# Transformer decoder layer with modulation, differential attention and an MLP

A Trainium2 kernel in raw Bass, and a series of changes to it. Each change is traced through the code, then its result is given.

The kernel runs five phases in turn: modulation and normalization, the QKV projection, attention, output mixing and a chunked MLP. Each phase has its own SBUF and PSUM tensors and one hand-written program per engine, ordered by semaphores. In `attend`, a loop over eight heads walks 16 query blocks per head: the tensor engine forms `scores` in `ps_s`, the vector engine adds the bias into `sc`, the scalar engine exponentiates, and the vector engine combines the two maps. The tensor engine then transposes each group of up to 512 keys into a bank of `ps_t`, the scalar engine copies it to `p_hi`, and the vector engine (even groups) or GPSIMD (odd groups) writes the remainder to `p_lo`, which `pv` multiplies by the values. The sync engine gives some semaphores an initial credit, so a wait on a count can refer to work one or two buffers back.

## The inputs

The reference program's inputs, by name, type and shape:

~~~text
x: float32 [1, 2048, 1024]
c: float32 [1, 1024]
rel_bias: float32 [32, 16]
w_ada: float32 [1, 1024, 6144]
b_ada: float32 [1, 6144]
norm_mix: float32 [1, 1024]
norm_mlp: float32 [1, 1024]
mlp_w1: float32 [1, 1024, 4096]
mlp_w2: float32 [1, 4096, 1024]
da_w_qkv: float32 [1, 1024, 3072]
da_w_o: float32 [1, 1024, 1024]
da_q_gain: float32 [1, 64]
da_k_gain: float32 [1, 64]
da_lam_q1: float32 [1, 64]
da_lam_k1: float32 [1, 64]
da_lam_q2: float32 [1, 64]
da_lam_k2: float32 [1, 64]
da_sub_gain: float32 [1, 128]
lru_w_in: float32 [0, 1024, 2048]
lru_conv_w: float32 [0, 4, 1024]
lru_conv_b: float32 [0, 1024]
lru_w_x: float32 [0, 4, 256, 256]
lru_b_x: float32 [0, 1024]
lru_w_a: float32 [0, 4, 256, 256]
lru_b_a: float32 [0, 1024]
lru_a_param: float32 [0, 1024]
lru_w_out: float32 [0, 1024, 1024]
dil_w_qkv: float32 [0, 1024, 9216]
dil_w_o: float32 [0, 1024, 1024]
dil_q_gain: float32 [0, 64]
dil_k_gain: float32 [0, 64]
~~~

## The kernel

This version passes the check below. Parts that the changes do not touch are left out, as marked.

~~~python
import math
from contextlib import ExitStack
import concourse.bass as bass
import numpy as np
from concourse import mybir
F32 = mybir.dt.float32
F32R = mybir.dt.float32r
ALU = mybir.AluOpType
ACT = mybir.ActivationFunctionType
AX_X = mybir.AxisListType.X
P = 128
D = 1024
S = 2048
F = 4 * D
DB = D // P
TB = S // P
HD = 64
HEADS = D // (2 * HD)
BANK = 512
SUPER = S // BANK
EPS = 1e-6
LAMBDA_INIT = 0.8 - 0.6 * math.exp(-0.3 * 0)
BUCKETS = 32
REL_MAX = 2048
MASK = 1e30
DIAG = S + P
FAR = 3.0e38
# ... lines 28 to 37 left out
class Scratch:
    def __init__(self, nc):
        def dram(name, shape):
            return nc.dram_tensor(name, shape, F32, kind="Internal").ap()
# ... lines 42 to 52 left out
def f32(ap):
    return ap.bitcast(F32)
def settle(eng, passed):
    eng.sem_inc(passed, 1)
class Persist:
    def __init__(self, nc, ctx):
        def sb(name, shape, dt=F32):
            return ctx.enter_context(nc.sbuf_tensor(name, shape, dt))
# ... lines 61 to 67 left out
        self.passed = ctx.enter_context(nc.semaphore("passed"))
def modulate(nc, ins, keep, scr, ht_hi, ht_lo):
    ADA_N = 512
    CHUNKS = 6 * D // ADA_N
    CJ = ADA_N // P
    with ExitStack() as ctx:
        def sb(name, shape, dt=F32):
            return ctx.enter_context(nc.sbuf_tensor(name, shape, dt))
        def pb(name, shape):
            return ctx.enter_context(nc.psum_tensor(name, shape, F32))
        def sem(name):
            return ctx.enter_context(nc.semaphore(name))
# ... lines 80 to 120 left out
        SMALL = 17
        ada_v = ins["w_ada"][0].rearrange("(b p) n -> p b n", p=P)
        x_v = ins["x"][0].rearrange("(t p) d -> p t d", p=P)
        with nc.Block() as block:
            @block.sync
            def _(sp):
                with nc.allow_non_contiguous_dma(reason="columns of small vectors"):
                    col = lambda a: a.rearrange("(b p) -> p b", p=P)
                    loads = [(ccol[:, 0, :], col(ins["c"][0])), (bcol[:], col(ins["b_ada"][0])),
                             (ncol[:, 0, :], col(ins["norm_mix"][0])), (ncol[:, 1, :], col(ins["norm_mlp"][0])),
                             (keep.sub_gain[:], col(ins["da_sub_gain"][0]))]
                    for half in range(2):
                        at = slice(half * HD, half * HD + HD)
                        for g, name in ((0, "da_q_gain"), (1, "da_q_gain"), (2, "da_k_gain"), (3, "da_k_gain")):
                            loads.append((keep.qk_gain[at, g:g + 1], ins[name][0].rearrange("(p b) -> p b", b=1)))
                    for n, name in enumerate(("da_lam_q1", "da_lam_k1", "da_lam_q2", "da_lam_k2")):
                        loads.append((lam[:, n, :], ins[name].to_broadcast([P, HD])))
                    assert len(loads) == SMALL
                    for to, src in loads:
                        sp.dma_start(to, src).then_inc(small_in, 16)
                sp.dma_start(rel[0:BUCKETS, :], ins["rel_bias"]).then_inc(small_in, 16)
                sp.dma_start(hot[:], ins["buckets"]).then_inc(small_in, 16)
                for n in range(CHUNKS):
                    if n >= 2:
                        sp.wait_ge(mod_part, n - 1)
                    sp.dma_start(ada[:, n % 2], ada_v[:, :, n * ADA_N:(n + 1) * ADA_N]).then_inc(ada_in[n % 2], 16)
                sp.wait_ge(row_ok, -(-DIAG // BANK))
                sp.dma_start(scr.bias_row, row[:]).then_inc(row_out, 16)
                sp.wait_ge(row_out, 16)
                for m in range(2 * HEADS):
                    sp.dma_start(scr.bias_skew[m].rearrange("(p y) -> p y", p=P)[:, 0:DIAG],
                                 scr.bias_row[m:m + 1, :].to_broadcast([P, DIAG])).then_inc(skew_out, 16)
                sp.wait_ge(skew_out, 16 * 2 * HEADS)
            @block.gpsimd
            def _(pool):
                nc.gpsimd.memset(keep.ident[:], 0.0).then_inc(pool_ok, 1)
                pool.wait_ge(pool_ok, 1)
                nc.gpsimd.affine_select(out=keep.ident[:], in_=keep.ident[:], compare_op=ALU.not_equal, fill=1.0,
                                        base=0, pattern=[[-1, P]], channel_multiplier=1).then_inc(ident_ok, 1)
# ... lines 160 to 245 left out
            def _(pe):
                def ada_chunk(n):
                    pe.wait_ge(ada_in[n % 2], 16 * (n // 2 + 1))
                    for j in range(CJ):
                        for b in range(DB):
                            mm = nc.tensor.matmul(ps_mod[:, n * CJ + j:n * CJ + j + 1], ada[:, n % 2, b, j * P:(j + 1) * P],
                                                  ccol[:, 0, b:b + 1], start=(b == 0), stop=(b == DB - 1))
                    mm.then_inc(mod_part, 1)
                def transposes(g):
                    pe.wait_ge(x_n, 4 * g + 4)
                    for d in range(DB):
                        n = DB * g + d
                        if n >= 4:
                            pe.wait_ge(h_f, n - 3)
                        for t in range(4):
                            mm = nc.tensor.transpose(ps_t[n % 4][:, t * P:(t + 1) * P], xg[:, t, d * P:(d + 1) * P],
                                                     keep.ident[:])
                        mm.then_inc(x_t, 1)
                pe.wait_ge(rel_ok, 1)
                pe.wait_ge(silu_d, 1)
                for n in range(-(-DIAG // BANK)):
# ... lines 267 to 269 left out
                    nc.tensor.matmul(ps_row[:, 0:w], rel[:], hot[:, n * BANK:n * BANK + w], start=True,
                                     stop=True).then_inc(row_mm, 1)
                pe.wait_ge(silu_d, 4)
                for n in range(4):
# ... lines 274 to 279 left out
def project(nc, ins, keep, scr, ht_hi, ht_lo):
    with ExitStack() as ctx:
        def sb(name, shape, dt=F32):
            return ctx.enter_context(nc.sbuf_tensor(name, shape, dt))
        def pb(name, shape):
            return ctx.enter_context(nc.psum_tensor(name, shape, F32))
        def sem(name):
            return ctx.enter_context(nc.semaphore(name))
# ... lines 288 to 314 left out
        QK, V = 4, 2
# ... lines 316 to 320 left out
        with nc.Block() as block:
            def split_hi(act, c, first=False):
                for b in range(DB):
                    act.wait_ge(w_in[b], c * 16 + 16)
                    if not first and b < DB - 1:
                        act.wait_ge(w_free, (c - 1) * (DB - 1) + b + 1)
                    elif not first:
                        act.wait_ge(mm_ok, c * TB)
                    nc.scalar.copy(w_hi[:, b], w_raw[:, b]).then_inc(w_hi_ok, 1)
            def split_lo(dve, c):
                for b in range(DB):
# ... lines 332 to 336 left out
            def _(sp):
                def load(c):
                    for b in range(DB):
                        sp.dma_start(w_raw[:, b], w_v[:, b, bass.ds(c * BANK, BANK)]).then_inc(w_in[b], 16)
                def load_next(c):
                    sp.wait_ge(w_hi_ok, c * DB + DB)
# ... lines 343 to 352 left out
                with sp.Fori(0, QK) as c:
                    load_next(c)
                    for t in range(TB):
                        sp.wait_ge(hi_ok, c * TB + t + 1)
                        settle(sp, keep.passed)
                        sp.dma_start(qkh[:, bass.ds(c * 4, 4), t * P:(t + 1) * P], heads(p_hi[:, t % 2])).then_inc(
                            stored[t % 2], 16)
                        sp.wait_ge(lo_ok, c * TB + t + 3)
                        settle(sp, keep.passed)
                        sp.dma_start(qkl[:, bass.ds(c * 4, 4), t * P:(t + 1) * P], heads(p_lo[:, t % 2])).then_inc(
                            stored[t % 2], 16)
                for v in range(V):
                    if v < V - 1:
                        load_next(QK + v)
                    for t in range(TB):
                        sp.wait_ge(v_hi_ok, v * TB + t + 1)
                        sp.dma_start(vh[:, 4 * v:4 * v + 4, t], heads(p_hi[:, t % 2])).then_inc(stored[t % 2], 16)
                        sp.wait_ge(ps_free, (QK + v) * TB + t + 5)
                        sp.dma_start(vl[:, 4 * v:4 * v + 4, t], heads(p_lo[:, t % 2])).then_inc(stored[t % 2], 16)
                for parity in range(2):
                    sp.wait_ge(stored[parity], 32 * (1 + (QK + V) * TB // 2))
            @block.gpsimd
            def _(pool):
                with pool.Fori(0, QK) as c:
                    for t in range(TB):
                        n = c * TB + t
                        pool.wait_ge(qt_ok, n + 3)
                        pool.wait_ge(stored[t % 2], (c * (TB // 2) + t // 2 + 1) * 32)
                        settle(pool, keep.passed)
                        nc.gpsimd.tensor_copy(p_hi[:, t % 2], qt[:, t % 2]).then_inc(hi_ok, 1)
                        pool.wait_ge(hi_ok, n + 1)
                        nc.gpsimd.tensor_tensor(p_lo[:, t % 2], qt[:, t % 2], f32(p_hi[:, t % 2]),
                                                ALU.subtract).then_inc(lo_ok, 1)
            @block.scalar
            def _(act):
                split_hi(act, 0, first=True)
                with act.Fori(0, QK) as c:
                    for t in range(TB):
                        n = c * TB + t
                        act.wait_ge(mm_ok, n + 1)
                        nc.scalar.activation(sq[:, t % 2], ps[t % 4][:], ACT.Square).then_inc(sq_ok, 1)
                        act.wait_ge(ss_ok, n + 1)
                        nc.scalar.activation(st[:, t % 2, 1], st[:, t % 2, 0], ACT.Sqrt, bias=keep.eps[:],
                                             scale=1.0 / HD).then_inc(sd_ok, 1)
                        if t == TB - 2:
                            split_hi(act, c + 1)
                        act.wait_ge(t_ok, n + 3)
                        act.wait_ge(lo_ok, n + 1)
                        settle(act, keep.passed)
                        nc.scalar.activation(qt[:, t % 2], pst[t % 2][:], ACT.Copy,
                                             scale=keep.qk_gain[:, bass.ds(c, 1)]).then_inc(qt_ok, 1)
                for v in range(V):
                    for t in range(TB):
                        if v < V - 1 and t == TB - 1:
                            split_hi(act, QK + v + 1)
                        act.wait_ge(mm_ok, (QK + v) * TB + t + 1)
                        act.wait_ge(stored[t % 2], 32 * (QK * TB // 2 + (v * TB + t) // 2 + 1))
                        nc.scalar.copy(p_hi[:, t % 2], ps[t % 4][:]).then_inc(v_hi_ok, 1)
            @block.vector
            def _(dve):
                split_lo(dve, 0)
                with dve.Fori(0, QK) as c:
                    for t in range(TB):
                        n = c * TB + t
                        if t == TB - 1:
                            split_lo(dve, c + 1)
                        dve.wait_ge(sq_ok, n + 1)
                        nc.vector.tensor_reduce(st[:, t % 2, 0], sq[:, t % 2].rearrange("p (g d) -> p g d", d=HD), AX_X,
                                                ALU.add).then_inc(ss_ok, 1)
                        dve.wait_ge(sd_ok, n + 1)
                        nc.vector.reciprocal(st[:, t % 2, 1], st[:, t % 2, 1]).then_inc(ri_ok, 1)
                        dve.wait_ge(ri_ok, n + 1)
                        dve.wait_ge(t_ok, n + 1)
                        nc.vector.tensor_tensor(qn[:, t % 2].rearrange("p (g d) -> p g d", d=HD),
                                                ps[t % 4][:].rearrange("p (g d) -> p g d", d=HD),
                                                st[:, t % 2, 1].rearrange("p (g b) -> p g b", b=1).to_broadcast([P, 8, HD]),
                                                ALU.mult).then_inc(ps_free, 1)
                for v in range(V):
                    for t in range(TB):
                        if v < V - 1 and t == TB - 1:
                            split_lo(dve, QK + v + 1)
                        dve.wait_ge(v_hi_ok, v * TB + t + 1)
                        nc.vector.tensor_tensor(p_lo[:, t % 2], ps[t % 4][:], f32(p_hi[:, t % 2]),
                                                ALU.subtract).then_inc(ps_free, 1)
            @block.tensor
            def _(pe):
                def product(c, t):
# ... lines 440 to 442 left out
                    for b in range(DB):
# ... lines 444 to 448 left out
                        if t == TB - 1 and b < DB - 1:
                            mm.then_inc(w_free, 1)
                    mm.then_inc(mm_ok, 1)
                def transposes(c, t):
                    n = c * TB + t
                    pe.wait_ge(ps_free, n + 5)
                    pe.wait_ge(qt_ok, n + 1)
                    for k in range(4):
                        mm = nc.tensor.transpose(pst[t % 2][:, k * P:(k + 1) * P], qn[:, t % 2, k * P:(k + 1) * P],
                                                 keep.ident[:])
                    mm.then_inc(t_ok, 1)
                product(0, 0)
                with pe.Fori(0, QK) as c:
# ... lines 462 to 469 left out
def attend(nc, keep, scr):
    UNIT = 2 * BANK
    STEPS = TB
    SLOTS = 5
    WAYS = 2
    def keys(i):
        return (STEPS - i) * P
    def units(i):
        return -(-keys(i) // UNIT)
    def groups(i):
        return -(-keys(i) // BANK)
    def units_before(i):
        return sum(2 * units(k) for k in range(i))
    def groups_before(i):
        return sum(groups(k) for k in range(i))
    def pv_before(q):
        return sum(SUPER - k for k in range(q))
    UNITS, GROUPS, PV_GROUPS = units_before(STEPS), groups_before(STEPS), pv_before(SUPER)
    EACH = GROUPS // WAYS
    assert GROUPS % (2 * WAYS) == 0 and PV_GROUPS % SLOTS == 0 and UNITS % 2 == 0
    PV_AT = {4: [(0, 0), (0, 1)], 5: [(0, 2)], 6: [(0, 3)], 8: [(1, 0)], 9: [(1, 1)], 10: [(1, 2)],
             12: [(2, 0)], 13: [(2, 1)]}
    OUT_AT = {7: 0, 11: 1, 14: 2}
    def bank_of(n):
        return 2 if n % 2 else n // 2 % 2
    def slot_view(t, i, g, w):
        c = (STEPS - 1 - i) % 4
        slot = (pv_before(i // 4) + g) % SLOTS
        return t[:, slot, 0:w // P, c * P:(c + 1) * P]
    with ExitStack() as ctx:
        def sb(name, shape, dt=F32):
            return ctx.enter_context(nc.sbuf_tensor(name, shape, dt))
        def pb(name, shape):
            return ctx.enter_context(nc.psum_tensor(name, shape, F32))
        def sem(name):
            return ctx.enter_context(nc.semaphore(name))
# ... lines 506 to 512 left out
        p_hi = sb("pt_hi", [P, SLOTS, 4, BANK], F32R)
        p_lo = sb("pt_lo", [P, SLOTS, 4, BANK], F32R)
        tf = sb("tf", [P, 2, BANK])
        o_sb = sb("o_sb", [P, 2, BANK])
        low = sb("low", [P, 2, 2, 2])
        den = sb("den", [P, 2, TB])
        coef = sb("coef", [P, 2])
        dens = sb("dens", [P, TB, HEADS])
        ps_s = pb("ps_s", [P, 2, UNIT])
        ps_t = [pb(f"ps_u{i}", [P, BANK]) for i in range(3)]
        ps_o = pb("ps_o", [P, BANK])
        qk_in = [sem(f"qk_in{c}") for c in range(SUPER)]
        v_in = [sem(f"v_in{c}") for c in range(SUPER)]
        b_in = [sem(f"b_in{c}") for c in range(SUPER)]
        s_ok = sem("s_ok")
        a_ok = sem("a_ok")
        e_ok = sem("e_ok")
        rec_ok = sem("rec_ok")
        coef_ok = sem("coef_ok")
# ... lines 532 to 542 left out
        def heads_of(eng, body):
            with eng.Fori(0, HEADS - 1) as h:
                body(h, False)
            body(HEADS - 1, True)
        def following(h, i, last):
            if i < STEPS - 1:
                return h, i + 1
            return None if last else (h + 1, 0)
        with nc.Block() as block:
            @block.sync
            def _(sp):
# ... lines 554 to 565 left out
                def load_v(h, c):
                    at = slice(4 * c, 4 * c + 4)
                    for to, src in ((v_hi, scr.v_hi), (v_lo, scr.v_lo)):
                        sp.dma_start(f32(to[:, at]), src[bass.ds(h, 1)].rearrange("i p t e -> p (i t) e")[:, at]).then_inc(
                            v_in[c], 16)
                def load_bias(h, x):
# ... lines 572 to 574 left out
                def store_o(h, q):
                    cols = slice((SUPER - 1 - q) * BANK, (SUPER - q) * BANK)
                    sp.wait_ge(o_ok, h * SUPER + q + 2)
                    settle(sp, keep.passed)
                    sp.dma_start(scr.o_t[bass.ds(h, 1)].rearrange("i p s -> p (i s)")[:, cols], o_sb[:, q % 2]).then_inc(
                        o_out[q % 2], 16)
                def head(h, last):
                    for q in range(SUPER):
                        c = SUPER - 1 - q
                        if not last:
                            sp.wait_ge(s_ok, h * UNITS + units_before(4 * q + 4))
                            settle(sp, keep.passed)
                            load_chunk(h + 1, c)
                            sp.wait_ge(a_ok, h * UNITS + units_before(4 * q + 4) + 2)
                            settle(sp, keep.passed)
                            load_bias(h + 1, q)
                            if q:
                                sp.wait_ge(pv_ok, h * PV_GROUPS + pv_before(q) + SLOTS)
                                settle(sp, keep.passed)
                                load_v(h + 1, c + 1)
                        if q:
                            store_o(h, q - 1)
                    if not last:
                        sp.wait_ge(pv_ok, h * PV_GROUPS + PV_GROUPS + SLOTS)
                        settle(sp, keep.passed)
                        load_v(h + 1, 0)
                    store_o(h, SUPER - 1)
                sp.sem_inc(a_ok, 2)
                sp.sem_inc(t_ok, 1)
                sp.sem_inc(even_lo, 2)
                sp.sem_inc(odd_hi, 1)
                sp.sem_inc(odd_lo, 2)
                sp.sem_inc(pv_ok, SLOTS)
                sp.sem_inc(o_ok, 1)
                for i in range(2):
                    sp.sem_inc(o_out[i], 16)
                for c in reversed(range(SUPER)):
                    load_chunk(0, c)
                    load_bias(0, SUPER - 1 - c)
                for c in range(SUPER):
                    load_v(0, c)
                heads_of(sp, head)
                sp.wait_ge(d_ok, 2 * HEADS)
                sp.dma_start(scr.l_sum, dens[:]).then_inc(d_out, 16)
                sp.wait_ge(d_out, 16)
                for i in range(2):
                    sp.wait_ge(o_out[i], 16 * (1 + HEADS * SUPER // 2))
            @block.tensor
            def _(pe):
                def scores(h, i, m, u):
                    n = units_before(i) + m * units(i) + u
                    pe.wait_ge(a_ok, h * UNITS + n + 1)
                    q_cols = slice((STEPS - 1 - i) * P, (STEPS - i) * P)
                    if i == 0 and m == 0 and u == 0:
                        pe.wait_ge(qk_in[SUPER - 1], (h + 1) * 96)
                    for b in range(2 * u, min(2 * u + 2, groups(i))):
                        w = min(BANK, keys(i) - b * BANK)
                        if i == 0 and m == 0:
                            pe.wait_ge(qk_in[b], (h + 1) * 96)
                        out = ps_s[:, n % 2, (b % 2) * BANK:(b % 2) * BANK + w]
                        for k in (k_hi, k_lo):
                            mm = nc.tensor.matmul(out, q_st[:, m, q_cols], k[:, m, b * BANK:b * BANK + w],
                                                  start=(k is k_hi), stop=(k is k_lo))
                    mm.then_inc(s_ok, 1)
                def transposes(h, i, g):
                    n = groups_before(i) + g
                    before = units_before(i) // 2
                    pe.wait_ge(c_ok, h * (UNITS // 2) + before + g // 2 + 1)
                    pe.wait_ge(odd_hi if n % 2 else even_lo, h * EACH + n // 2 + 1)
                    w = min(BANK, keys(i) - g * BANK)
                    for k in range(w // P):
                        at = g * BANK + k * P
                        mm = nc.tensor.transpose(ps_t[bank_of(n)][:, k * P:(k + 1) * P], sc[:, i % 2, 0, at:at + P],
                                                 keep.ident[:])
                    mm.then_inc(t_ok, 1)
                def pv(h, q, g):
                    s = SUPER - 1 - q
                    slot = (pv_before(q) + g) % SLOTS
                    n = groups_before(4 * q + 3) + g + 1
                    pe.wait_ge(even_lo, h * EACH + (n + 1) // 2 + 2)
                    pe.wait_ge(odd_lo, h * EACH + n // 2 + 2)
                    pe.wait_ge(v_in[g], (h + 1) * 32)
                    if g == 0:
                        pe.wait_ge(o_ok, h * SUPER + q + 1)
                    for kb in range(4 * g, 4 * g + 4):
                        c0 = max(kb - 4 * s, 0) * P
                        for v, p in ((v_hi, p_lo), (v_lo, p_hi), (v_hi, p_hi)):
                            mm = nc.tensor.matmul(ps_o[:, c0:BANK], v[:, kb], p[:, slot, kb % 4, c0:BANK],
                                                  start=(kb == 0 and p is p_lo),
                                                  stop=(kb == 4 * s + 3 and v is v_hi and p is p_hi))
                    mm.then_inc(pv_ok, 1)
                def head(h, last):
                    for i in range(STEPS):
                        then = following(h, i, last)
                        if then:
                            for u in range(units(then[1])):
                                scores(*then, 1, u)
                        for q, g in PV_AT.get(i, []):
                            pv(h, q, g)
                        for g in range(groups(i)):
                            transposes(h, i, g)
                        then = then and following(*then, last)
                        if then:
                            for u in range(units(then[1])):
                                scores(*then, 0, u)
                    pv(h, SUPER - 1, 0)
                for m in range(2):
                    for u in range(units(0)):
                        scores(0, 0, m, u)
                for u in range(units(1)):
                    scores(0, 1, 0, u)
                heads_of(pe, head)
            @block.scalar
            def _(act):
                def exponentials(h, i, m):
                    u = units_before(i) + (m + 1) * units(i)
                    act.wait_ge(a_ok, h * UNITS + u + 2)
                    s = sc[:, i % 2, m, 0:keys(i)]
                    nc.scalar.activation(s, s, ACT.Exp, bias=low[:, i % 2, m, units(i) - 1:units(i)], scale=-1.0,
                                         accum_out=den[:, m, i:i + 1]).then_inc(e_ok, 1)
                def out_of_psum(h, i, g):
                    n = groups_before(i) + g
                    w = min(BANK, keys(i) - g * BANK)
                    act.wait_ge(t_ok, h * GROUPS + n + 2)
                    if n % 2:
                        act.wait_ge(odd_lo, h * EACH + n // 2 + 1)
                        nc.scalar.copy(tf[:, (n // 2) % 2, 0:w], ps_t[2][:, 0:w])
                    if i % 4 == 0:
                        act.wait_ge(pv_ok, h * PV_GROUPS + pv_before(i // 4) + g + 1)
                    nc.scalar.copy(slot_view(p_hi, i, g, w), ps_t[bank_of(n)][:, 0:w].rearrange("p (k c) -> p k c", c=P)
                                   ).then_inc(odd_hi if n % 2 else even_hi, 1)
                def out_super(h, q):
                    act.wait_ge(pv_ok, h * PV_GROUPS + pv_before(q + 1) + SLOTS)
                    act.wait_ge(o_out[q % 2], 16 * (h * (SUPER // 2) + q // 2 + 1))
                    nc.scalar.copy(o_sb[:, q % 2], ps_o[:]).then_inc(o_ok, 1)
                def head(h, last):
                    for i in range(STEPS):
                        then = following(h, i, last)
                        if then:
                            exponentials(*then, 0)
                        for g in range(groups(i)):
                            out_of_psum(h, i, g)
                        if then:
                            exponentials(*then, 1)
                        if i in OUT_AT:
                            out_super(h, OUT_AT[i])
                    out_super(h, SUPER - 1)
                for m in range(2):
                    exponentials(0, 0, m)
                heads_of(act, head)
            @block.gpsimd
            def _(pool):
                def head(h, last):
                    for i in range(STEPS):
                        for g in range(groups(i)):
                            n = groups_before(i) + g
                            if n % 2 == 0:
                                continue
                            w = min(BANK, keys(i) - g * BANK)
                            pool.wait_ge(odd_hi, h * EACH + n // 2 + 2)
                            nc.gpsimd.tensor_tensor(slot_view(p_lo, i, g, w),
                                                    tf[:, (n // 2) % 2, 0:w].rearrange("p (k c) -> p k c", c=P),
                                                    f32(slot_view(p_hi, i, g, w)), ALU.subtract).then_inc(odd_lo, 1)
                heads_of(pool, head)
            @block.vector
            def _(dve):
                def add_bias(h, i, m, u, first=False):
                    n = units_before(i) + m * units(i) + u
                    dve.wait_ge(s_ok, h * UNITS + n + 1)
                    w = min(UNIT, keys(i) - u * UNIT)
                    x0 = i * P + u * UNIT
                    if i == 0 and m == 0:
                        for x in (2 * u, 2 * u + 1):
                            dve.wait_ge(b_in[x], (h + 1) * 16)
                    if u:
                        dve.wait_ge(a_ok, h * UNITS + n + 2)
                    read = groups_before(i - 1) if i >= 2 else -groups(STEPS - 1) if i == 0 else 0
                    if not first:
                        dve.wait_ge(t_ok, h * GROUPS + read + 1)
                    settle(dve, keep.passed)
                    nc.vector.tensor_tensor_reduce(sc[:, i % 2, m, u * UNIT:u * UNIT + w], ps_s[:, n % 2, 0:w],
                                                   bias[:, m, x0:x0 + w], 1.0,
                                                   low[:, i % 2, m, 0:1] if u else FAR, ALU.add, ALU.min,
                                                   low[:, i % 2, m, u:u + 1]).then_inc(a_ok, 1)
                def weigh(h, i):
                    n = h * STEPS + i
                    dve.wait_ge(e_ok, n * 2 + 2)
                    nc.vector.reciprocal(coef[:, 0:1], den[:, 1, i:i + 1]).then_inc(rec_ok, 1)
                    dve.wait_ge(rec_ok, n + 1)
                    nc.vector.scalar_tensor_tensor(out=coef[:, 1:2], in0=den[:, 0, i:i + 1], scalar=keep.neg_lambda[:],
                                                   in1=coef[:, 0:1], op0=ALU.mult, op1=ALU.mult).then_inc(coef_ok, 1)
                    dve.wait_ge(coef_ok, n + 1)
                def combine(h, i, u):
                    if u == 0:
                        weigh(h, i)
                    at = slice(u * UNIT, min((u + 1) * UNIT, keys(i)))
                    a, b = sc[:, i % 2, 0, at], sc[:, i % 2, 1, at]
                    nc.vector.scalar_tensor_tensor(out=a, in0=b, scalar=coef[:, 1:2], in1=a, op0=ALU.mult,
                                                   op1=ALU.add).then_inc(c_ok, 1)
                def split_lo(h, i, g):
                    n = groups_before(i) + g
                    dve.wait_ge(even_hi, h * EACH + n // 2 + 1)
                    w = min(BANK, keys(i) - g * BANK)
                    nc.vector.tensor_tensor(slot_view(p_lo, i, g, w), ps_t[bank_of(n)][:, 0:w].rearrange("p (k c) -> p k c", c=P),
                                            f32(slot_view(p_hi, i, g, w)), ALU.subtract).then_inc(even_lo, 1)
                def keep_sums(h, i0, i1):
                    nc.vector.tensor_copy(dens[:, i0:i1, bass.ds(h, 1)],
                                          den[:, 0, i0:i1].rearrange("p (t b) -> p t b", b=1)).then_inc(d_ok, 1)
                def head(h, last):
                    for i in range(STEPS):
                        then = following(h, i, last)
                        evens = [g for g in range(groups(i)) if (groups_before(i) + g) % 2 == 0]
                        if i == STEPS - 1:
                            keep_sums(h, 0, i)
                        if then:
                            for u in range(units(then[1])):
                                add_bias(*then, 0, u)
                        for u in range(units(i)):
                            combine(h, i, u)
                        adds = [(*then, 1, u) for u in range(units(then[1]))] if then else []
                        while adds or evens:
                            if adds:
                                add_bias(*adds.pop(0))
                            if evens:
                                split_lo(h, i, evens.pop(0))
                    keep_sums(h, STEPS - 1, STEPS)
                for m in range(2):
                    for u in range(units(0)):
                        add_bias(0, 0, m, u, first=True)
                heads_of(dve, head)
def mix(nc, ins, keep, scr):
    with ExitStack() as ctx:
        def sb(name, shape, dt=F32):
            return ctx.enter_context(nc.sbuf_tensor(name, shape, dt))
        def pb(name, shape):
            return ctx.enter_context(nc.psum_tensor(name, shape, F32))
        def sem(name):
            return ctx.enter_context(nc.semaphore(name))
# ... lines 813 to 878 left out
        with nc.Block() as block:
            @block.sync
            def _(sp):
                def loads(t):
                    if t >= 2:
                        sp.wait_ge(ta_ok, t - 1)
                        sp.wait_ge(x1_ok, t - 1)
                    sp.dma_start(ot[:, t % 2], ot_v[:, :, t * P:(t + 1) * P]).then_inc(o_in[t % 2], 16)
                    sp.dma_start(xr[:, t % 2], x_v[t]).then_inc(x_in[t % 2], 16)
                sp.dma_start(den[:], scr.l_sum).then_inc(den_in, 16)
                loads(0)
                loads(1)
                for hh in range(HEADS):
                    if hh >= 2:
                        sp.wait_ge(wo_lo_ok, hh - 1)
                    sp.dma_start(wo_raw[:, hh % 2], wo_v[hh]).then_inc(wo_in[hh % 2], 16)
                for t in range(TB):
                    if t + 2 < TB:
                        loads(t + 2)
                    sp.wait_ge(x1_ok, t + 1)
                    sp.dma_start(x1_v[t], x1[:, t % 2]).then_inc(x1_out[t % 2], 16)
                    sp.wait_ge(hhi_ok, t + 1)
                    sp.dma_start(scr.h2_hi[:, :, t * P:(t + 1) * P], f32(blocks(h_hi[:, t % 2]))).then_inc(h_out[t % 2], 16)
                    sp.wait_ge(hlo_ok, t + 1)
                    sp.dma_start(scr.h2_lo[:, :, t * P:(t + 1) * P], f32(blocks(h_lo[:, t % 2]))).then_inc(h_out[t % 2], 16)
                for i in range(2):
                    sp.wait_ge(x1_out[i], 16 * TB // 2)
                    sp.wait_ge(h_out[i], 32 * TB // 2)
            @block.gpsimd
            def _(pool):
                for t in range(TB):
                    pool.wait_ge(of_ok, t + 1)
                    if t >= 2:
                        pool.wait_ge(y_ok, 2 * (t - 1))
                    nc.gpsimd.tensor_copy(o_hi[:, t % 2], of[:]).then_inc(ohi_ok, 1)
                    pool.wait_ge(ohi_ok, t + 1)
                    nc.gpsimd.tensor_tensor(o_lo[:, t % 2], of[:], f32(o_hi[:, t % 2]), ALU.subtract).then_inc(olo_ok, 1)
            @block.scalar
            def _(act):
# ... lines 918 to 935 left out
                def second_affine(t):
# ... lines 937 to 946 left out
                    if t >= 2:
                        act.wait_ge(h_out[t % 2], 32 * (t // 2))
                    nc.scalar.copy(h_hi[:, t % 2], hf[:, t % 2]).then_inc(hhi_ok, 1)
                for hh in range(HEADS):
                    act.wait_ge(wo_in[hh % 2], 16 * (hh // 2 + 1))
                    nc.scalar.copy(wo_hi[:, hh], wo_raw[:, hh % 2]).then_inc(wo_hi_ok, 1)
                norm_stats(0)
                for t in range(TB):
# ... lines 955 to 962 left out
            def _(dve):
                def gate_row(first, j):
                    if j:
                        dve.wait_ge(gate_m, j)
# ... lines 967 to 1025 left out
            def _(pe):
                def transposes_a(t):
# ... lines 1028 to 1030 left out
                    for hh in range(HEADS):
                        mm = nc.tensor.transpose(ps_a[:, hh * P:(hh + 1) * P], ot[:, t % 2, hh], keep.ident[:])
                    mm.then_inc(ta_ok, 1)
                def transposes_b(t):
                    pe.wait_ge(on_ok, t + 1)
                    if t:
                        pe.wait_ge(of_ok, t)
                    for hh in range(HEADS):
                        mm = nc.tensor.transpose(ps_b[:, hh * P:(hh + 1) * P], on[:, hh * P:(hh + 1) * P], keep.ident[:])
                    mm.then_inc(tb_ok, 1)
                def product(t, n):
                    pe.wait_ge(olo_ok, t + 1)
# ... lines 1043 to 1047 left out
                    for hh in range(HEADS):
# ... lines 1049 to 1053 left out
                        mm = nc.tensor.matmul(ps_y[:, at], o_lo[:, t % 2, hs], wo_hi[:, hh, at], start=False,
                                              stop=(hh == HEADS - 1))
                    mm.then_inc(y_ok, 1)
                def transposes_d(t):
                    pe.wait_ge(xn_ok, t + 1)
                    if t:
                        pe.wait_ge(hf_ok, t)
                    for d in range(DB):
                        mm = nc.tensor.transpose(ps_d[:, d * P:(d + 1) * P], xn[:, d * P:(d + 1) * P], keep.ident[:])
                    mm.then_inc(td_ok, 1)
                for j in range(DB):
                    pe.wait_ge(gate_d, j + 1)
                    nc.tensor.matmul(ps_y[:, j * P:(j + 1) * P], ones[:], diag[:], start=True, stop=True).then_inc(gate_m, 1)
                transposes_a(0)
                transposes_b(0)
# ... lines 1069 to 1078 left out
def mlp(nc, ins, keep, scr, out):
    HALVES = 2
    HT = S // HALVES
    FC = 256
    CHUNKS = F // FC
    FB = FC // P
    TG = HT // BANK
    HB = HT // P
    UB = BANK // P
    NB = D // BANK
    with ExitStack() as ctx:
        def sb(name, shape, dt=F32):
            return ctx.enter_context(nc.sbuf_tensor(name, shape, dt))
        def pb(name, shape):
            return ctx.enter_context(nc.psum_tensor(name, shape, F32))
        def sem(name):
            return ctx.enter_context(nc.semaphore(name))
# ... lines 1096 to 1128 left out
        YB = UB * NB
# ... lines 1130 to 1145 left out
        with nc.Block() as block:
            @block.sync
            def _(sp):
                def load_w(i, f):
                    sp.wait_ge(w_lo_ok[0], i + 1)
                    settle(sp, keep.passed)
                    sp.dma_start(raw[0], w1_v[:, :, bass.ds(f * FC, FC)]).then_inc(w_in[0], 16)
                    sp.wait_ge(w_lo_ok[1], i + 1)
                    settle(sp, keep.passed)
                    sp.dma_start(raw[1], w2_v[:, bass.ds(f * FB, FB)]).then_inc(w_in[1], 16)
                def load_h(half, g):
                    if half:
# ... lines 1158 to 1167 left out
                for half in range(HALVES):
# ... lines 1169 to 1177 left out
                    for t in range(HB):
                        unit = ((half + 1) * CHUNKS - 1) * TG + t // UB
                        sp.wait_ge(add_ok, unit * YB + (t % UB + 1) * NB + 4)
                        sp.dma_start(out_v[half * HB + t], acc[:, t]).then_inc(acc_out[t], 16)
                for t in range(HB):
                    sp.wait_ge(acc_out[t], 16 * HALVES)
            @block.gpsimd
            def _(pool):
                def w2_gate(i):
                    pool.wait_ge(w_in[1], i * 16 + 16)
                    for b in range(FB):
                        g = nc.gpsimd.tensor_tensor(raw[1][:, b], raw[1][:, b], gate[:], ALU.mult)
                    g.then_inc(w2g_ok, 1)
                def unit_lo(i, g):
                    for fb in range(FB):
                        b = (i * TG + g) * FB + fb
                        pool.wait_ge(ghi_ok, b + 1)
                        nc.gpsimd.tensor_tensor(g_lo[:, g, fb], r[:, fb], f32(g_hi[:, g, fb]), ALU.subtract).then_inc(glo_ok, 1)
                def head(half, i):
                    w2_gate(i)
                    unit_lo(i, 0)
                def body(half, i, parity, last):
                    if not last:
                        w2_gate(i + 1)
                    unit_lo(i, 1)
                    if not last:
                        unit_lo(i + 1, 0)
                pool.wait_ge(gate_ok, NB)
                rounds(pool, head, body)
            @block.scalar
            def _(act):
                def split(i, parity, more=0):
                    act.wait_ge(y_ok, i * (TG * YB) + more)
                    for m in range(2):
                        if m == 0:
                            act.wait_ge(w_in[0], i * 16 + 16)
                        else:
                            act.wait_ge(w2g_ok, i + 1)
                        nc.scalar.copy(hi[m][:, parity], raw[m]).then_inc(w_hi_ok[m], 1)
                def unit(i, g):
                    for fb in range(FB):
                        b = (i * TG + g) * FB + fb
# ... lines 1220 to 1223 left out
                        act.wait_ge(y_ok, (i * TG + g + 1) * YB)
                        nc.scalar.copy(g_hi[:, g, fb], r[:, fb]).then_inc(ghi_ok, 1)
                def head(half, i):
                    split(i, 0, more=1)
                    unit(i, 0)
# ... lines 1229 to 1257 left out
                def head(half, i):
                    split(i, 0)
                    squares(i, 0)
# ... lines 1261 to 1310 left out
                def head(half, i):
                    hidden(half, i, 0, 0)
# ... lines 1313 to 1324 left out
def decoder_layer(nc, ins, out):
    scr = Scratch(nc)
    with ExitStack() as ctx:
        keep = Persist(nc, ctx)
        with ExitStack() as both:
            ht_hi = both.enter_context(nc.sbuf_tensor("ht_hi", [P, DB, S], F32R))
            ht_lo = both.enter_context(nc.sbuf_tensor("ht_lo", [P, DB, S], F32R))
# ... lines 1332 to 1336 left out
_INS = ["x", "c", "rel_bias", "w_ada", "b_ada", "norm_mix", "norm_mlp", "mlp_w1", "mlp_w2", "da_w_qkv", "da_w_o",
        "da_q_gain", "da_k_gain", "da_lam_q1", "da_lam_k1", "da_lam_q2", "da_lam_k2", "da_sub_gain"]
def kernel(**inputs):
# ... lines 1340 to 1343 left out
    for name in _INS:
        a = np.ascontiguousarray(inputs[name])
        arrays[f"in_{name}"] = a
        ins[name] = nc.dram_tensor(f"in_{name}", a.shape, mybir.dt.from_np(a.dtype), kind="ExternalInput").ap()
    table = bucket_table()
    arrays["in_buckets"] = table
    ins["buckets"] = nc.dram_tensor("in_buckets", table.shape, F32, kind="ExternalInput").ap()
    out = nc.dram_tensor("out", (1, S, D), F32, kind="ExternalOutput").ap()
# ... lines 1352 to 1355 left out
~~~

## The check

Each version is built for the chip and then run in the instruction-level simulator with its race detector on. The run must end, and the outputs must be finite and agree with the reference within bounds. A version can fail by a data race (a PSUM bank conflict among them), a semaphore race, a deadlock, NaN or inf, wrong values, a read of memory that it has not written, or a refusal by the build. The simulator fills memory that was never written with NaN and refuses most reads of bytes that still belong to an earlier tile.

## Change 1, to the kernel above

~~~diff
--- before.py
+++ after.py
@@ -601,7 +601,7 @@
                     store_o(h, SUPER - 1)
                 sp.sem_inc(a_ok, 2)
                 sp.sem_inc(t_ok, 1)
-                sp.sem_inc(even_lo, 2)
+                sp.sem_inc(even_lo, 1)
                 sp.sem_inc(odd_hi, 1)
                 sp.sem_inc(odd_lo, 2)
                 sp.sem_inc(pv_ok, SLOTS)
~~~

The change lowers the initial credit that the sync engine gives `even_lo` from two to one and leaves every wait on that semaphore as it was. Two things are to be checked: whether `even_lo` can reach the count that each `pv` waits for, including a head's last, and whether `transposes` writes an even bank of `ps_t` only after its earlier contents have been read.

`even_lo` starts at 1 and gains 1 per `split_lo`, 20 per head. `pv` waits for `h * EACH + (n + 1) // 2 + 2`, which is now one even split more than its n groups contain. For a head's last, n = 40 and the wait is 20h + 22, while that head's splits end at 20h + 21. Calls up to step 10 find the extra split in a step already transposed. At step 12, `12: [(2, 0)]` runs `pv` with n = 35, so head 0 waits for 20. Steps 0 to 11 hold 36 groups, 18 of them even, so the count stands at 19.

The nineteenth even group is group 36, the only group of step 12. Its `split_lo` waits for `even_hi` 19. The scalar copy that gives it waits for `t_ok` 38, and the credit plus 36 transposes make 37. The missing transpose stands behind that `pv` on the tensor engine, which closes the ring.

For even n, `transposes` now demands n / 2 splits, all earlier even groups, so no even bank is overwritten unread. The engines still stop.

Verdict: it deadlocks.

Result: the version deadlocked.

~~~text
DeadlockException: Deadlock detected!
simulate(): machine quiescent with 7 timeline(s) still parked — deadlock:
  Core 0: ACT waits for PE, PE waits for DVE, DVE waits for ACT.
  The program has branches, so an instruction said to be still to come may never run.
  Core 0: ACT is stuck at I-5786 (RegisterAlu, just before kernel.py:704): tt_ok (Sem169) is 37 and must be >= 38. PE I-4090 (Matmult, kernel.py:647) adds 1 on each pass of its loop, and PE is stuck in that loop at I-4704; 79 more instructions would add to it.
  Core 0: PE is stuck at I-4704 (RegisterAlu, just before kernel.py:662): even_lo (Sem171) is 19 and must be >= 20. DVE I-6260 (TensorTensor, kernel.py:778) adds 1 on each pass of its loop, and DVE is stuck in that loop at I-6742; 39 more instructions would add to it.
[cut]
~~~

## Change 2, to the kernel above

~~~diff
--- before.py
+++ after.py
@@ -519,7 +519,7 @@
         coef = sb("coef", [P, 2])
         dens = sb("dens", [P, TB, HEADS])
         ps_s = pb("ps_s", [P, 2, UNIT])
-        ps_t = [pb(f"ps_u{i}", [P, BANK]) for i in range(3)]
+        ps_t = [pb(f"ps_u{i}", [P, BANK]) for i in range(WAYS)]
         ps_o = pb("ps_o", [P, BANK])
         qk_in = [sem(f"qk_in{c}") for c in range(SUPER)]
         v_in = [sem(f"v_in{c}") for c in range(SUPER)]
@@ -601,7 +601,7 @@
                     store_o(h, SUPER - 1)
                 sp.sem_inc(a_ok, 2)
                 sp.sem_inc(t_ok, 1)
-                sp.sem_inc(even_lo, 2)
+                sp.sem_inc(even_lo, 1)
                 sp.sem_inc(odd_hi, 1)
                 sp.sem_inc(odd_lo, 2)
                 sp.sem_inc(pv_ok, SLOTS)
@@ -644,14 +644,14 @@
                     w = min(BANK, keys(i) - g * BANK)
                     for k in range(w // P):
                         at = g * BANK + k * P
-                        mm = nc.tensor.transpose(ps_t[bank_of(n)][:, k * P:(k + 1) * P], sc[:, i % 2, 0, at:at + P],
+                        mm = nc.tensor.transpose(ps_t[n % 2][:, k * P:(k + 1) * P], sc[:, i % 2, 0, at:at + P],
                                                  keep.ident[:])
                     mm.then_inc(t_ok, 1)
                 def pv(h, q, g):
                     s = SUPER - 1 - q
                     slot = (pv_before(q) + g) % SLOTS
                     n = groups_before(4 * q + 3) + g + 1
-                    pe.wait_ge(even_lo, h * EACH + (n + 1) // 2 + 2)
+                    pe.wait_ge(even_lo, h * EACH + (n + 1) // 2 + 1)
                     pe.wait_ge(odd_lo, h * EACH + n // 2 + 2)
                     pe.wait_ge(v_in[g], (h + 1) * 32)
                     if g == 0:
@@ -698,10 +698,10 @@
                     act.wait_ge(t_ok, h * GROUPS + n + 2)
                     if n % 2:
                         act.wait_ge(odd_lo, h * EACH + n // 2 + 1)
-                        nc.scalar.copy(tf[:, (n // 2) % 2, 0:w], ps_t[2][:, 0:w])
+                        nc.scalar.copy(tf[:, (n // 2) % 2, 0:w], ps_t[1][:, 0:w])
                     if i % 4 == 0:
                         act.wait_ge(pv_ok, h * PV_GROUPS + pv_before(i // 4) + g + 1)
-                    nc.scalar.copy(slot_view(p_hi, i, g, w), ps_t[bank_of(n)][:, 0:w].rearrange("p (k c) -> p k c", c=P)
+                    nc.scalar.copy(slot_view(p_hi, i, g, w), ps_t[n % 2][:, 0:w].rearrange("p (k c) -> p k c", c=P)
                                    ).then_inc(odd_hi if n % 2 else even_hi, 1)
                 def out_super(h, q):
                     act.wait_ge(pv_ok, h * PV_GROUPS + pv_before(q + 1) + SLOTS)
@@ -775,7 +775,7 @@
                     n = groups_before(i) + g
                     dve.wait_ge(even_hi, h * EACH + n // 2 + 1)
                     w = min(BANK, keys(i) - g * BANK)
-                    nc.vector.tensor_tensor(slot_view(p_lo, i, g, w), ps_t[bank_of(n)][:, 0:w].rearrange("p (k c) -> p k c", c=P),
+                    nc.vector.tensor_tensor(slot_view(p_lo, i, g, w), ps_t[0][:, 0:w].rearrange("p (k c) -> p k c", c=P),
                                             f32(slot_view(p_hi, i, g, w)), ALU.subtract).then_inc(even_lo, 1)
                 def keep_sums(h, i0, i1):
                     nc.vector.tensor_copy(dens[:, i0:i1, bass.ds(h, 1)],
~~~

The change reduces `ps_t` from three banks to two, one for even groups and one for odd, and lowers by one both the `even_lo` credit and the count `pv` waits for. Two things are to be checked: whether `transposes` overwrites `ps_t[0]` only after `split_lo` has read the previous even group, and whether `pv` starts only after every `p_lo` piece it reads is written.

`transposes` writes `ps_t[n % 2]`, so all even groups share `ps_t[0]`, and for even n it waits for `even_lo` at `h * EACH + n // 2 + 1`. With a credit of 1 that is 20h + n / 2 splits: every even group before n, including n - 2, the bank's last occupant. `split_lo` runs only for groups in `evens` and starts after `even_hi`, which the scalar copy of the same group raises. The one count therefore covers both readers of the bank. For odd n, `odd_hi` with its credit of 1 likewise asks for all n // 2 earlier odd copies out of `ps_t[1]`. The tighter even wait closes no ring: the `split_lo` of group n - 2 stands on the vector engine behind `add_bias` calls whose scores the tensor engine issues before that step's transposes.

`pv` sets n to `groups_before(4 * q + 3) + g + 1`, because the last piece of its slot is group g of step 4q + 3. The first n groups contain (n + 1) // 2 even ones, and the new wait less the new credit is exactly that number. For q = 2, g = 0, n is 35, the wait is 19, and the eighteenth split is group 34, step 11's first. `odd_lo` keeps its 2 against `+ 2`, so n // 2 odd pieces are also written before the product reads them.

Verdict: it passes the check.

Result: the version passed the check.

## Change 3, to the kernel above

~~~diff
--- before.py
+++ after.py
@@ -698,10 +698,10 @@
                     act.wait_ge(t_ok, h * GROUPS + n + 2)
                     if n % 2:
                         act.wait_ge(odd_lo, h * EACH + n // 2 + 1)
-                        nc.scalar.copy(tf[:, (n // 2) % 2, 0:w], ps_t[2][:, 0:w])
+                        nc.scalar.copy(tf[:, (n // 2) % 2, 0:w], ps_t[1][:, 0:w])
                     if i % 4 == 0:
                         act.wait_ge(pv_ok, h * PV_GROUPS + pv_before(i // 4) + g + 1)
-                    nc.scalar.copy(slot_view(p_hi, i, g, w), ps_t[bank_of(n)][:, 0:w].rearrange("p (k c) -> p k c", c=P)
+                    nc.scalar.copy(slot_view(p_hi, i, g, w), ps_t[n % 2][:, 0:w].rearrange("p (k c) -> p k c", c=P)
                                    ).then_inc(odd_hi if n % 2 else even_hi, 1)
                 def out_super(h, q):
                     act.wait_ge(pv_ok, h * PV_GROUPS + pv_before(q + 1) + SLOTS)
~~~

The change makes `out_of_psum` read `ps_t[1]` for odd groups and `ps_t[0]` for even ones, while `transposes` and `split_lo` still choose banks through `bank_of`. Two things are to be checked: whether `out_of_psum` reads the bank into which `transposes` wrote the same group, and whether `split_lo` subtracts `p_hi` from the bank out of which that `p_hi` was copied.

`transposes` writes `ps_t[bank_of(n)]`: bank 0 for group 0, bank 2 for group 1, bank 1 for group 2. For group 1 of head 0, `out_of_psum` waits for `t_ok` at `h * GROUPS + n + 2` = 3, which with the credit of 1 means transposes 0 and 1. It then copies `ps_t[1][:, 0:w]` into `tf`. Neither transpose touched that bank. Its first writer in `attend` is group 2, which waits for a second `combine` (`g // 2 + 1` = 2), and no wait places that write before the copy.

The PSUM tensors of `attend` fill all eight banks (4 + 3 + 1), so the bank holds only what earlier phases left there. The scalar engine reads `ps_t[1]` before `attend` has written it, and the simulator refuses such a read. On a chip, group 1 would be replaced by foreign data.

`split_lo` and the copy agree on bank 0 for group 0. For group 2, `p_hi` comes from `ps_t[0]` while `split_lo` subtracts it from `ps_t[1]`, a second fault. Group 1 precedes group 2 on the scalar engine, so its read is met first.

Verdict: it reads memory that it has not written, or goes out of bounds.

Result: the version read memory that it had not written, or went out of bounds.

~~~text
RuntimeError: Attempt to read data for psum tensor ps_u1 (id: 15) accessed memory that's potentially conflicting with
  - ps_q1 (line 285, 
~~~

## Change 4, on top of change 2

~~~diff
--- before.py
+++ after.py
@@ -490,8 +490,6 @@
     PV_AT = {4: [(0, 0), (0, 1)], 5: [(0, 2)], 6: [(0, 3)], 8: [(1, 0)], 9: [(1, 1)], 10: [(1, 2)],
              12: [(2, 0)], 13: [(2, 1)]}
     OUT_AT = {7: 0, 11: 1, 14: 2}
-    def bank_of(n):
-        return 2 if n % 2 else n // 2 % 2
     def slot_view(t, i, g, w):
         c = (STEPS - 1 - i) % 4
         slot = (pv_before(i // 4) + g) % SLOTS
@@ -784,13 +782,15 @@
                     for i in range(STEPS):
                         then = following(h, i, last)
                         evens = [g for g in range(groups(i)) if (groups_before(i) + g) % 2 == 0]
+                        adds = [(*then, 0, u) for u in range(units(then[1]))] if then else []
                         if i == STEPS - 1:
                             keep_sums(h, 0, i)
-                        if then:
-                            for u in range(units(then[1])):
-                                add_bias(*then, 0, u)
                         for u in range(units(i)):
+                            if adds:
+                                add_bias(*adds.pop(0))
                             combine(h, i, u)
+                        for unit in adds:
+                            add_bias(*unit)
                         adds = [(*then, 1, u) for u in range(units(then[1]))] if then else []
                         while adds or evens:
                             if adds:
~~~

The change deletes `bank_of` and, on the vector engine, alternates the next step's first-map `add_bias` units with the current step's `combine` units. Two things are to be checked: whether each `add_bias` now placed before a `combine` waits only on work that does not need that `combine`, and whether every next-step unit is still issued once, in `a_ok` order, when the unit counts differ.

`add_bias` for step i + 1 waits on `s_ok` for scores that the tensor engine issues one step ahead, behind `then = then and following(*then, last)`. Its `t_ok` wait, `h * GROUPS + read + 1` less the credit, asks for groups_before(i) transposes, those of steps up to i - 1, which rest on earlier steps' `combine`. At step 15, `read` is -1 and the count is 40h + 39, again all but step 15's. The `b_in` loads for the next head follow at most the 48 adds of this head, the last of which the vector engine issues at step 14. For u = 1 the `a_ok` wait names the preceding add of the same program. None of these needs the `combine` that now follows, and the two touch different halves, `sc[:, (i + 1) % 2]` and `sc[:, i % 2]`.

The unit counts are 2 and 2 up to step 6, 2 and 1 at step 7, 1 and 1 from 8 to 14, and 1 and 2 at step 15. At step 7 the guard `if adds:` skips the second pop. At step 15 `for unit in adds:` issues the second unit before `adds` is rebound to map 1. Each unit is issued once, in rising n.

Verdict: it passes the check.

Result: the version passed the check.

## Change 5, on top of change 4

~~~diff
--- before.py
+++ after.py
@@ -664,23 +664,27 @@
                 def head(h, last):
                     for i in range(STEPS):
                         then = following(h, i, last)
+                        rest = []
                         if then:
-                            for u in range(units(then[1])):
-                                scores(*then, 1, u)
+                            h1, i1 = then
+                            for u in range(units(i1)):
+                                scores(h1, i1, 0, u)
+                            if units(i1) == 1:
+                                scores(h1, i1, 1, 0)
+                            else:
+                                rest = [0, 1]
                         for q, g in PV_AT.get(i, []):
                             pv(h, q, g)
                         for g in range(groups(i)):
                             transposes(h, i, g)
-                        then = then and following(*then, last)
-                        if then:
-                            for u in range(units(then[1])):
-                                scores(*then, 0, u)
+                            if g >= 1 and rest:
+                                scores(h1, i1, 1, rest.pop(0))
+                        for u in rest:
+                            scores(h1, i1, 1, u)
                     pv(h, SUPER - 1, 0)
                 for m in range(2):
                     for u in range(units(0)):
                         scores(0, 0, m, u)
-                for u in range(units(1)):
-                    scores(0, 1, 0, u)
                 heads_of(pe, head)
             @block.scalar
             def _(act):
@@ -708,9 +712,11 @@
                 def head(h, last):
                     for i in range(STEPS):
                         then = following(h, i, last)
+                        for g in range(min(2, groups(i))):
+                            out_of_psum(h, i, g)
                         if then:
                             exponentials(*then, 0)
-                        for g in range(groups(i)):
+                        for g in range(2, groups(i)):
                             out_of_psum(h, i, g)
                         if then:
                             exponentials(*then, 1)
@@ -736,7 +742,7 @@
                 heads_of(pool, head)
             @block.vector
             def _(dve):
-                def add_bias(h, i, m, u, first=False):
+                def add_bias(h, i, m, u):
                     n = units_before(i) + m * units(i) + u
                     dve.wait_ge(s_ok, h * UNITS + n + 1)
                     w = min(UNIT, keys(i) - u * UNIT)
@@ -746,9 +752,8 @@
                             dve.wait_ge(b_in[x], (h + 1) * 16)
                     if u:
                         dve.wait_ge(a_ok, h * UNITS + n + 2)
-                    read = groups_before(i - 1) if i >= 2 else -groups(STEPS - 1) if i == 0 else 0
-                    if not first:
-                        dve.wait_ge(t_ok, h * GROUPS + read + 1)
+                    if i >= 2:
+                        dve.wait_ge(t_ok, h * GROUPS + groups_before(i - 1))
                     settle(dve, keep.passed)
                     nc.vector.tensor_tensor_reduce(sc[:, i % 2, m, u * UNIT:u * UNIT + w], ps_s[:, n % 2, 0:w],
                                                    bias[:, m, x0:x0 + w], 1.0,
@@ -800,7 +805,7 @@
                     keep_sums(h, STEPS - 1, STEPS)
                 for m in range(2):
                     for u in range(units(0)):
-                        add_bias(0, 0, m, u, first=True)
+                        add_bias(0, 0, m, u)
                 heads_of(dve, head)
 def mix(nc, ins, keep, scr):
     with ExitStack() as ctx:
~~~

The change issues both maps' `scores` one step ahead, evacuates two groups before the first `exponentials`, and limits the `t_ok` wait in `add_bias` to `i >= 2` with a count one lower. Two things are to be checked: whether every transpose reading `sc[:, i % 2]` has finished before `add_bias` rewrites it, and whether the new engine orders leave no circular wait.

`sc[:, i % 2]` was last read by the transposes of step i - 2. The `t_ok` wait now asks for `h * GROUPS + groups_before(i - 1)`, which with the credit of 1 leaves the last of those groups uncovered, and steps 0 and 1 have no such wait. `add_bias` also waits for `s_ok` at `h * UNITS + n + 1`. The tensor engine issues those scores within step i - 1, after every transpose of step i - 2; for steps 0 and 1 of a later head the same holds against steps 14 and 15 of the head before. The Trainium skill's page "TensorE: Matmul & The Clock Gate" states that a transpose is a matmul and that matmuls start and complete in program order, so the `s_ok` count shows that those reads have ended.

For the orders, within a head map 0's scores need only adds issued a step earlier, so `combine` and the transposes of groups 0 and 1 proceed. The scalar engine copies those two before its first `exponentials`. Map 1's unit 0 is scored after group 1, so the vector engine passes that add, reaches `split_lo` and frees the bank for an even group 2 (an odd one needs the scalar copy of group 0), behind which unit 1 is scored. None of these waits points forward.

Verdict: it passes the check.

Result: the version passed the check.
